# A change to a kernel

A Trainium2 kernel in Tile. Each change is traced through the code before it is run; then its result is given, and at the end why.

## The inputs

From the reference program:

~~~python
D_MODEL = 1024
BATCH = 1
SEQ = 512
DEPTH = 1
CHUNK = 64
HEAD_DIM = 64
N_HEADS_SB = 4
N_HEADS_CH = 8
CONV_CH = 256
CONV_WIDTH = 3
N_PREV_CHUNKS = 8
BAND = (N_PREV_CHUNKS + 1) * CHUNK
REL_CLIP = 128
Q_BLOCK = 128
D_SB = N_HEADS_SB * HEAD_DIM
D_CH = N_HEADS_CH * HEAD_DIM
D_MIX = D_SB + D_CH + CONV_CH
D_IN = 3 * D_SB + 3 * D_CH + 3 * CONV_CH
N_OUT_GROUPS = D_MIX // HEAD_DIM
D_FF = ((8 * D_MODEL // 3 + 255) // 256) * 256
EPS = 1e-6
CONV_CH_2 = D_MODEL
CONV_WIDTH_2 = 31
N_Q_HEADS = 16
N_KV_HEADS = 2
GROUP = N_Q_HEADS // N_KV_HEADS
ATTN_W = N_Q_HEADS * HEAD_DIM
KV_W = N_KV_HEADS * HEAD_DIM
WINDOW = 128
BLOCK = 128
ROPE_THETA = 10000.0
PEER_HEADS = 8
N_KEYS = 128
N_EXPERTS = N_KEYS * N_KEYS
PEER_DKEY = 256
PEER_DHALF = PEER_DKEY // 2
PEER_TOPK = 16
PEER_CHUNK = 128
IN_COLS = 2 * CONV_CH_2 + ATTN_W + 2 * KV_W + 2 * D_MODEL
NEG = -1e30
_drawn_inputs = setup_inputs
def setup_inputs(seed=0):
    out = dict(first_inputs(seed))
    for name, value in second_inputs(seed + 1).items():
        if name != "x":
            out[name + "_2"] = value
    return out
def setup_inputs(seed=0):
    import zlib
    import numpy as np
    out = dict(_drawn_inputs(seed))
    spreads = {}
    factors = {'q_norm_w': 4.404,
     'k_norm_w': 5.506,
     'out_norm_w': 3.567,
     'ffn_norm_w': 4.873,
     'norm1_g_2': 8.0,
     'b_in_2': 8.0,
     'conv_b_2': 64.0,
     'conv_ln_g_2': 64.0,
     'conv_ln_b_2': 64.0,
     'attn_sinks_2': 200.0,
     'norm2_g_2': 64.0,
     'final_g_2': 23.037}
    for name, (base, spread) in spreads.items():
        noise = np.random.default_rng([zlib.crc32(name.encode()), seed]).standard_normal(out[name].shape)
        drawn = base * np.exp(spread * noise) if base else spread * noise
        out[name] = __import__('jax').numpy.asarray(drawn.astype(out[name].dtype))
    for name, factor in factors.items():
        out[name] = (out[name] * factor).astype(out[name].dtype)
    return out
~~~

## The kernel

This version passes the check below. Parts that the changes do not touch are left out, as marked.

~~~python
import math
from itertools import chain
from contextlib import ExitStack
import numpy as np
import concourse.bass as bass
import concourse.tile as tile
from concourse import mybir
F32 = mybir.dt.float32
F32R = mybir.dt.float32r
BF16 = mybir.dt.bfloat16
I32 = mybir.dt.int32
U32 = mybir.dt.uint32
AF = mybir.ActivationFunctionType
ALU = mybir.AluOpType
AX = mybir.AxisListType
PSUM = bass.MemoryType.PSUM
DRAM = bass.MemoryType.DRAM
P = 128
T = 512
D = 1024
KT = 8
NB = 4
EPS = 1e-6
NEG = -1e30
NFF = 22
NOCT = 16
TBB = 5
TUNE = dict(l1=5, sb=2, l2=5, z1=3.5, zk=0.0, w1=3.0, s1=6.0, sk=0.003, p1=3.0, stag=1.0, s2=4.0, p2=2.8, r1=2.5, r2=5.0,
            o2=3.0, cv=1.0, cg=1.7, g=3.0, gy=6.0)
SEQ1 = "v012a3gggggg"
GSP = (2, 4, 6, 8)
CVG = (1, 3, 5)
PRE1 = ((0, 3, 4, 1, 2), (6, 5), (7,))
TC = 16
NTC = T // TC
NRES = 2
VORD = list(range(NOCT - 1, NOCT - 1 - NRES, -1)) + list(range(NOCT - NRES))
PAR = {}
_n = 0
for _name, _w in (("attn_norm", 8), ("out_norm", 8), ("ffn_norm", 8), ("qn", 1), ("kn", 1), ("cw1", 6),
                  ("norm1", 8), ("b_in", 42), ("cw2", 248), ("cb2", 8), ("ln_g", 8), ("ln_b", 8),
                  ("norm2", 8), ("final", 8), ("inv", 1), ("sinks", 16), ("bv", 128), ("rbc", 8)):
    PAR[_name] = (_n, _w)
    _n += _w
NPAR = _n
U_GLU = 24 + 8 + 66
NU_BASE = U_GLU + 42 + 24 + 16
class Merge:
    def __init__(self, **width):
        self.t = 0.0
        self.width = width
        self.active = []
        self.queue = {k: [] for k in width}
    def spawn(self, lane, gen):
        self.queue[lane].append(gen)
        self.fill(lane)
    def fill(self, lane):
        while self.queue[lane] and sum(e[2] == lane for e in self.active) < self.width[lane]:
            self.active.append([self.t, self.queue[lane].pop(0), lane])
    def side(self, lanes=None):
        s = min((e for e in self.active if lanes is None or e[2] in lanes), key=lambda e: e[0])
        self.t = max(self.t, s[0])
        try:
            cost, gap = next(s[1])
        except StopIteration:
            self.active.remove(s)
            self.fill(s[2])
            return
        self.t += cost
        s[0] = self.t + gap
    def drain(self, lanes):
        while any(e[2] in lanes for e in self.active):
            self.side()
    def run(self, gen):
        out = []
        def top():
            out.append((yield from gen))
        for cost in top():
            if isinstance(cost, tuple):
                self.drain(cost)
                continue
            if callable(cost):
                while not cost():
                    self.side()
                continue
            self.t += cost
            while self.active and min(e[0] for e in self.active) <= self.t:
                self.side()
        return out[0]
def body(tc, a, upto=None, auto=False):
    nc = tc.nc
    V, S, G, PE = nc.vector, nc.scalar, nc.gpsimd, nc.tensor
    with ExitStack() as ctx:
        if not auto:
            ctx.enter_context(tc.manual_schedule())
        def mkpool(stack, name, **k):
            return stack.enter_context(tc.tile_pool(name=name, bufs=1, **k))
        cst = mkpool(ctx, "cst")
        wp = mkpool(ctx, "wp")
        hx = mkpool(ctx, "hx")
        ap = mkpool(ctx, "ap")
        def slot(name, dt=F32):
            return ap.tile([P, KT, T], dt, tag="slot", name=name, bufs=2)
        dr = mkpool(ctx, "dr", space=DRAM)
        preload = lambda i: nc.scalar.preload_act_table_set(i)
        xT = cst.tile([P, KT, T], F32, name="xT")
        x_in = a["x_t"].rearrange("p (k t) -> p k t", k=KT)
        par = cst.tile([P, NPAR], F32, name="par")
        nc.scalar.dma_start(par, a["par"])
        nc.sync.dma_start(xT[:, 0:2], x_in[:, 0:2])
        def pc(name, i=0, n=1):
            c = PAR[name][0] + i
            return par[:, c:c + n]
        ones = cst.tile([P, P], F32, name="ones")
        V.memset(ones, 1.0)
        nones = cst.tile([P, P], F32, name="nones")
        V.memset(nones, -1.0)
        half = cst.tile([P, 64], F32, name="half")
        V.memset(half, -0.5)
        ident = cst.tile([P, P], F32, name="ident")
        G.affine_select(ident, ones, pattern=[[1, P]], base=0, channel_multiplier=-1,
                        compare_op=ALU.is_equal, fill=0.0)
        ntri = cst.tile([P, P], F32, name="ntri")
        G.affine_select(ntri, nones, pattern=[[-1, P]], base=0, channel_multiplier=1,
                        compare_op=ALU.is_ge, fill=0.0)
        AHEAD = 2
        NU = NU_BASE + 256
# ... lines 128 to 130 left out
        def src(i):
            if i < NU_BASE:
                return a["w"], i // 2
            i -= NU_BASE
            return (a["u"], i // 2) if i < 128 else (a["v"], (i - 128) // 2)
        def feed(upto_unit):
            upto_unit = min(upto_unit, NU)
            while st["split"] < upto_unit:
                i = st["split"]
                while st["dma"] < min(i + 3, NU):
                    j = st["dma"]
                    t, n = src(j)
                    raws[j // 2] = wp.tile([P, 2, D], F32, tag="raw", name=f"raw{j}", bufs=2)
                    pr_ = t[n].rearrange("p (u c) -> p u c", u=2)
                    if j == 0:
                        for e in range(2):
                            nc.sync.dma_start(raws[0][:, e], pr_[:, e])
                            nc.sync.dma_start(xT[:, 2 + 3 * e:5 + 3 * e], x_in[:, 2 + 3 * e:5 + 3 * e])
                    else:
                        nc.sync.dma_start(raws[j // 2], pr_)
                    st["dma"] += 2
                r = raws[i // 2][:, i % 2, :]
                hi = wp.tile([P, D], F32R, tag="whi", name=f"w{i}h", bufs=3)
                lo = wp.tile([P, D], F32R, tag="wlo", name=f"w{i}l", bufs=3)
# ... lines 155 to 158 left out
        def unit(ahead=AHEAD):
            i = st["use"]
            feed(i + 1 + ahead)
            st["use"] += 1
            return parts.pop(i)
        prod_n = [0]
        cur = [None]
        def prod():
            if prod_n[0] % 8 == 0:
                cur[0] = unit()
            c = (prod_n[0] % 8) * P
            prod_n[0] += 1
            return cur[0][0][:, c:c + P], cur[0][1][:, c:c + P]
        def mm3(out, lh, ll, rh, rl, first, last):
            PE.matmul(out, lh, rl, start=first, stop=False)
            PE.matmul(out, ll, rh, start=False, stop=False)
            PE.matmul(out, lh, rh, start=False, stop=last)
        pps = ExitStack()
        ctx.enter_context(pps)
        psm = mkpool(pps, "psm", space=PSUM)
        ph = ExitStack()
        ctx.enter_context(ph)
        wk = mkpool(ph, "wk")
        NT2 = 48
        def t2(name, dt=F32):
            return wk.tile([P, T], dt, tag="t2", name=name, bufs=NT2)
        def pmm(name):
            return psm.tile([P, T], F32, tag="ps", name=name, bufs=8)
        psd = pmm
        def linear(hs, name):
            o = pmm(name)
            n = len(hs)
            for k in range(n):
                lh, ll = prod()
                mm3(o, lh, ll, hs[k][0], hs[k][1], k == 0, k == n - 1)
                yield 0.65
            return o
        def split(src, name, scale=None, lo_eng=V):
            h, l = t2(name + "h", F32R), t2(name + "l", F32R)
            if scale is None:
                S.activation(h, src, AF.Copy)
                lo_eng.tensor_tensor(l, src, h.bitcast(F32), ALU.subtract)
            else:
                S.activation(h, src, AF.Copy, scale=scale)
                lo_eng.scalar_tensor_tensor(l, src, scale, h.bitcast(F32), ALU.mult, ALU.subtract)
            return h, l
        def sumsq(acc, xk, k, name, E=V):
            if k == 0:
                acc = hx.tile([P, T], F32, tag="acc", name=name + "acc")
                S.activation(acc, xk, AF.Square)
            else:
                sq = t2(f"{name}sq{k}")
                S.activation(sq, xk, AF.Square)
                E.tensor_tensor(acc, acc, sq, ALU.add)
            return acc
        def rms_steps(acc, name, out, gap=0.0):
            yield 0, gap
            s_ = psd(name + "st")
            for b in range(NB):
                PE.matmul(s_[:, b:b + 1], acc[:, b * P:(b + 1) * P], ones[:, 0:1], start=True, stop=True)
            v = hx.tile([P, 2, NB], F32, tag="r4", name=name + "v", bufs=2)
            V.tensor_scalar(v[:, 0], s_[:, :NB], 1.0 / D, EPS, ALU.mult, ALU.add)
            G.tensor_tensor(v[:, 1], v[:, 0], half[:, :NB], ALU.pow)
            yield 0.3, 1.6
            rb = psd(name + "rb")
            for b in range(NB):
                PE.transpose(rb[:, b * P:(b + 1) * P], v[:, 1, b:b + 1].to_broadcast([P, P]), ident)
            r = hx.tile([P, T], F32, tag="rt", name=name + "r", bufs=1)
            S.activation(r, rb, AF.Copy)
            out[:] = [v[:, 1], r]
            yield 0.9, 0.6
        def norm_in(k, wname, nxt):
            if k == 0:
                cur_n[:] = [slot(wname + "h", F32R), slot(wname + "l", F32R)]
            h, l = cur_n[0][:, k], cur_n[1][:, k]
            S.activation(h, xT[:, k, :], AF.Copy, scale=pc(wname, k))
            V.scalar_tensor_tensor(l, xT[:, k, :], pc(wname, k), h.bitcast(F32), ALU.mult, ALU.subtract)
            nxt.append((h, l))
        cur_n = []
        preload("natural_log_exp_and_others")
        tn = TUNE
        mg = Merge(at=tn["l1"], sb=tn["sb"], ln=1, cv=1, cg=1, ls=1, oh=1)
        run = mg.run
        y_tok = [t2(f"y{k}").rearrange("p (b d) -> p b d", b=NB) for k in range(KT)]
        ys = [None] * KT
        def group_norm(g):
            yg = y_tok[g // 2][:, :, (g % 2) * 64:(g % 2) * 64 + 64]
            sq = wk.tile([P, NB, 64], F32, tag="gsq", name=f"gsq{g}", bufs=1)
            S.activation(sq, yg, AF.Square)
            s_ = wk.tile([P, 3, NB], F32, tag="gst", name=f"gst{g}", bufs=4)
            V.tensor_reduce(s_[:, 0], sq, axis=AX.X, op=ALU.add)
            V.tensor_scalar(s_[:, 1], s_[:, 0], 1.0 / 64, EPS, ALU.mult, ALU.add)
            G.tensor_tensor(s_[:, 2], s_[:, 1], half[:, :NB], ALU.pow)
            V.tensor_tensor(yg, yg, s_[:, 2][:, :, None].to_broadcast([P, NB, 64]), ALU.mult)
        def y_transpose(k):
            pt = psd(f"yT{k}")
            for b in range(NB):
                PE.transpose(pt[:, b * P:(b + 1) * P], y_tok[k][:, b, :], ident)
            ys[k] = split(pt, f"ys{k}", scale=pc("out_norm", k))
        Q = {}
        def sb_head(h):
            q, k = Q[f"qa{h // 2}"], Q[f"ka{h // 2}"]
            rows = slice((h % 2) * 64, (h % 2) * 64 + 64)
            wts = {}
            carry = None
            for kb in (3, 2, 1, 0):
                c0 = kb * P
                n = T - c0
                z = psd(f"z{h}{kb}")
                zz = z[:, c0:]
                PE.matmul(zz, k[rows, c0:c0 + P], q[rows, c0:], start=True, stop=True)
                ab = t2(f"ab{h}{kb}")
                S.activation(ab[:, c0:], zz, AF.Abs)
                S.activation(ab[:, c0:], ab[:, c0:], AF.Exp, scale=-1.0)
                S.activation(ab[:, c0:], ab[:, c0:], AF.Ln, bias=1.0)
                sp = t2(f"sp{h}{kb}")
                V.scalar_tensor_tensor(sp[:, c0:], zz, 0.0, ab[:, c0:], ALU.max, ALU.add)
                G.affine_select(sp[:, c0:c0 + P], sp[:, c0:c0 + P], pattern=[[1, P]], base=0,
                                channel_multiplier=-1, compare_op=ALU.is_gt, fill=0.0)
                yield n * 0.00167, tn["z1"] + n * tn["zk"]
                PE.matmul(zz, ntri, sp[:, c0:], start=False, stop=True, skip_group_check=True)
                if carry is not None:
                    PE.matmul(z[:, c0 + P:], nones, carry[:, c0 + P:], start=False, stop=True,
                              skip_group_check=True)
                w = t2(f"w{h}{kb}")
                S.activation(w[:, c0:], zz, AF.Exp)
# ... lines 285 to 287 left out
                if kb:
                    if carry is not None:
                        V.tensor_tensor(sp[:, c0 + P:], sp[:, c0 + P:], carry[:, c0 + P:], ALU.add)
                    carry = sp
                yield n * 0.003, tn["w1"]
            yield 0, 1.0
            o = psd(f"osb{h}")
# ... lines 295 to 306 left out
        def load_tb(h):
            if h < 8:
                tbs[h] = wk.tile([P, 256], F32, tag="tb", name=f"tb{h}", bufs=TBB)
                nc.sync.dma_start(tbs[h], a["tb"][h])
                G.memset(tbs[h][0:64, 192:256], NEG)
        def ch_head(h):
            q, k = qb_t[h // 2], kb_t[h // 2]
            rows = slice((h % 2) * 64, (h % 2) * 64 + 64)
            yield 0, tn["stag"] * (h % 2)
            tb = tbs.pop(h)
            sm = wk.tile([P, 2, NB], F32, tag="sm", name=f"sm{h}", bufs=5)
            for qb in range(NB):
# ... lines 319 to 328 left out
                m = wk.tile([P, 1], F32, tag="m", name=f"m{h}{qb}", bufs=8)
                V.tensor_reduce(m, s[:, :nk], axis=AX.X, op=ALU.max, negate=True)
                S.activation(s[:, :nk], s[:, :nk], AF.Exp, bias=m, accum_out=sm[:, 0, qb:qb + 1])
                yield nk * 0.00167, tn["s1"] + nk * tn["sk"]
                pt = psd(f"pt{h}{qb}")
                for kb in range(qb + 1):
                    PE.transpose(pt[:, kb * P:(kb + 1) * P], s[:, kb * P:(kb + 1) * P], ident)
                pT = t2(f"pT{h}{qb}")
                if qb % 2:
                    S.activation(pT[:, :nk], pt[:, :nk], AF.Copy)
                else:
                    V.tensor_copy(pT[:, :nk], pt[:, :nk])
                yield nk * 0.00167, tn["p1"]
                o = psd(f"och{h}{qb}")
                for kb in range(qb + 1):
# ... lines 344 to 351 left out
            if h % 2:
                yield 0, tn["gy"]
                y_transpose(2 + h // 2)
                yield 0.9, 0
        def conv_side(c, ac):
            yield 0, 6.0
            pt = psd(f"cvt{c}")
            for b in range(NB):
                PE.transpose(pt[:, b * P:(b + 1) * P], ac[:, b * P:(b + 1) * P], ident)
            V.tensor_copy(y_tok[6 + c], pt.rearrange("p (b d) -> p b d", b=NB))
            group_norm(12 + 2 * c)
            group_norm(13 + 2 * c)
            yield 0.9, tn["gy"]
            y_transpose(6 + c)
            yield 0.9, 0
# ... lines 367 to 371 left out
        rr = []
        mg.spawn("ln", rms_steps(acc, "n1", rr, 4.0))
        va = [t2(f"va{i}").rearrange("p (b c) -> p b c", b=2) for i in range(2)]
        qb_t, kb_t, vb = [], [], []
        qkr = wk.tile([P, 2, 8, NB], F32, name="qkr")
        qkw = cst.tile([P, 1], F32, name="qkw")
        V.tensor_tensor(qkw, pc("qn"), pc("kn"), ALU.mult)
        bsel = wk.tile([P, 2], F32, name="bsel")
# ... lines 380 to 395 left out
        def qk_stat(s, i, sq):
# ... lines 397 to 400 left out
            tmp = wk.tile([P, NB, 2], F32, tag="qkv", name=f"qkv{s}{i}", bufs=2)
# ... lines 402 to 416 left out
        def qk_pair(i, sqs):
            yield from qk_stat(0, i, sqs[0])
            yield from qk_stat(1, i, sqs[1])
            for h in (2 * i, 2 * i + 1):
                mg.spawn("at", ch_head(h))
        def block1():
# ... lines 423 to 425 left out
            for x in SEQ1:
                if x == "a":
                    for i, n in enumerate(("qa0", "qa1", "ka0", "ka1")):
                        o = yield from linear(hs, n)
                        if first:
                            yield ("ln",)
                            first = False
                        Q[n] = t2(n)
                        V.scalar_tensor_tensor(Q[n], o, 0.125 if i < 2 else 1.0, rr[1], ALU.mult, ALU.mult)
                    for b, o in enumerate((yield from v_proj(256, "va", hs))):
                        S.activation(va[b // 2][:, b % 2, :], o[:, :256], AF.Copy, scale=rr[0][:, b:b + 1])
                    for h in range(4):
                        mg.spawn("sb", sb_head(h))
                elif x == "v":
                    for b, o in enumerate((yield from v_proj(512, "vb", hs))):
                        if first:
                            yield ("ln",)
                            first = False
                        t = t2(f"vb{b}")
                        S.activation(t, o, AF.Copy, scale=rr[0][:, b:b + 1])
                        vb.append(t)
                elif x in "0123":
# ... lines 448 to 452 left out
                    for s in range(2):
                        o = yield from linear(hs, f"qkb{s}{i}")
                        if first:
                            yield ("ln",)
                            first = False
                        t = t2(f"qk{s}{i}")
# ... lines 459 to 464 left out
                        sqs.append(sq)
                    mg.spawn("ln", qk_pair(i, sqs))
                else:
                    i = len(gs)
                    o = yield from linear(hs, f"g{i}")
# ... lines 470 to 484 left out
                    V.tensor_tensor(ac, ac, gs[c], ALU.mult)
                    mg.spawn("cv", conv_side(c, ac))
            gs.clear()
            npre = 3
            us = [unit(0) for _ in range(npre)]
            pre = [pmm(f"wo{m}") for m in range(npre)]
            for ks in PRE1:
                for k in ks:
                    if ks is PRE1[-1]:
                        yield ("at", "sb", "ln", "cv")
                    yield lambda k=k: ys[k] is not None
                for m in range(npre):
                    for k in ks:
                        c = slice(k * P, (k + 1) * P)
                        mm3(pre[m], us[m][0][:, c], us[m][1][:, c], ys[k][0], ys[k][1], k == PRE1[0][0], k == PRE1[-1][-1])
                        yield 0.65
            us = hs = None
            feed(st["use"] + 2)
            acc = yield from residual(ys, "wo", "ffn_norm", fs, pre)
            ys[:] = [None] * KT
            return acc
        def residual(hs, name, wname, nxt, pre=()):
            acc = None
            for m in range(KT):
                o = pre[m] if m < len(pre) else (yield from linear(hs, f"{name}{m}"))
                V.tensor_tensor(xT[:, m, :], xT[:, m, :], o, ALU.add)
                norm_in(m, wname, nxt)
                acc = sumsq(acc, xT[:, m, :], m, name)
            return acc
        def dump(ts):
            for k in range(KT):
                nc.sync.dma_start(a["dbg"].rearrange("p (k t) -> p k t", k=KT)[:, k], ts[k])
        fs = []
        acc = run(block1())
        if upto == "x1":
            return dump([xT[:, k] for k in range(KT)])
        mg.spawn("ln", rms_steps(acc, "n2", rr, 2.0))
        hid, ns = [], []
        def ffn():
            for i in range(NFF):
                og = yield from linear(fs, f"gate{i}")
                if i == 0:
                    yield ("ln",)
                ou = yield from linear(fs, f"up{i}")
                g_, u_ = t2(f"sg{i}"), t2(f"su{i}")
# ... lines 530 to 533 left out
                hid.append(split(g_, f"hid{i}", lo_eng=G))
            fs.clear()
            return (yield from residual(hid, "down", "norm1", ns))
        cos_t = wk.tile([P, T], F32, name="cos_t")
        sin_t = wk.tile([P, T], F32, name="sin_t")
        hpi = wk.tile([P, 1], F32, name="hpi")
        V.memset(hpi, math.pi / 2)
        def rope_tables():
            pi_ = wk.tile([P, T], I32, tag="t2", name="posi", bufs=NT2)
# ... lines 543 to 548 left out
            c1 = 6.28125
            c2 = float(np.float32(np.floor((2 * math.pi - c1) * 2.0 ** 21) / 2.0 ** 21))
            c3 = float(np.float32(2 * math.pi - c1 - c2))
            for c in (c1, c2, c3):
                V.scalar_tensor_tensor(ang, kf, -c, ang, ALU.mult, ALU.add)
# ... lines 554 to 557 left out
            yield 0, 0
        preload("silu_and_others")
        mg.spawn("at", rope_tables())
        acc = run(ffn())
        hid.clear()
        if upto == "x2":
            return dump([xT[:, k] for k in range(KT)])
        perm = wk.tile([P, P], F32, name="perm")
        V.memset(perm, 0.0)
        for g in range(2):
            c = 64 * g
            V.tensor_scalar(perm[:, c:c + 32], ident[:, c + 32:c + 64], -1.0, None, ALU.mult)
            V.tensor_copy(perm[:, c + 32:c + 64], ident[:, c:c + 32])
        identb = wk.tile([P, P], BF16, name="identb")
        V.tensor_copy(identb, ident)
        band = wk.tile([P, 2, 4 * P], BF16, name="band")
        zb = wk.tile([P, P], BF16, name="zb")
        V.memset(zb, 0.0)
        for c in range(8):
            blk = band[:, c // 4, (c % 4) * P:(c % 4 + 1) * P]
            if c == 0:
                V.memset(blk, NEG)
            elif c % 2 == 0:
                G.affine_select(blk, zb, pattern=[[1, P]], base=0, channel_multiplier=-1,
                                compare_op=ALU.is_gt, fill=NEG)
            else:
                G.affine_select(blk, zb, pattern=[[-1, P]], base=0, channel_multiplier=1,
                                compare_op=ALU.is_ge, fill=NEG)
        nsk = wk.tile([P, 16], F32, name="nsk")
        V.tensor_scalar(nsk, pc("sinks", 0, 16), -1.0, None, ALU.mult)
        onesd = wk.tile([P, P], F32, name="onesd")
        V.memset(onesd, 1.0 / D)
        mg.spawn("ln", rms_steps(acc, "n3", rr, 2.0))
        cys, s1 = [None] * KT, {}
        def conv31(i, u):
            E, e = (G, "g") if i in CVG else (V, "v")
            acc = t2(f"cy{i}")
            w = lambda j: pc("cw2", i * 31 + j)
            E.tensor_scalar(acc, u, w(30), pc("cb2", i), ALU.mult, ALU.add)
            for s in range(1, 31):
                if E is V:
                    V.scalar_tensor_tensor(acc[:, s:], u[:, :T - s], w(30 - s), acc[:, s:], ALU.mult, ALU.add)
                    yield 0, tn["cv"]
                else:
                    t = t2(f"cvt{i}{s}")
                    S.activation(t[:, s:], u[:, :T - s], AF.Copy, scale=w(30 - s))
                    G.tensor_tensor(acc[:, s:], acc[:, s:], t[:, s:], ALU.add)
                    yield 0, tn["cg"]
            cys[i] = acc
            if e in s1:
                E.tensor_tensor(s1[e], s1[e], acc, ALU.add)
            else:
                s1[e] = t2("s1" + e)
                E.tensor_copy(s1[e], acc)
            yield 0, 0.6
        cs = []
        def layer_norm():
            V.tensor_tensor(s1["v"], s1["v"], s1["g"], ALU.add)
            yield 0, 8.0
            mup = psd("mu")
            PE.matmul(mup, onesd, s1["v"], start=True, stop=True)
            mu = s1["g"]
            S.activation(mu, mup, AF.Copy)
            yield 0.9, 0.5
            acc = None
            for i in range(KT):
                (V, G)[i % 2].tensor_tensor(cys[i], cys[i], mu, ALU.subtract)
                acc = sumsq(acc, cys[i], i, "ln")
                yield 0, 0.8
            lr = []
            yield from rms_steps(acc, "ln", lr, 6.0)
            for i in range(KT):
                V.scalar_tensor_tensor(cys[i], cys[i], pc("ln_g", i), lr[1], ALU.mult, ALU.mult)
                S.activation(cys[i], cys[i], AF.Silu, bias=pc("ln_b", i))
                cs.append(split(cys[i], f"cs{i}", lo_eng=(V, G)[i % 2]))
                yield 0, 1.2
            s1.clear()
            cys.clear()
        kt2, v2, q2 = [], [], [None] * KT
        def rope(t, name, put):
            yield 0, tn["r1"]
            rot = psd(name + "rot")
            PE.matmul(rot, perm, t, start=True, stop=True)
            t_ = t2(name + "r")
            G.tensor_tensor(t_, t, cos_t, ALU.mult)
            V.tensor_tensor(t, rot, sin_t, ALU.mult)
            G.tensor_tensor(t_, t_, t, ALU.add)
            put(t_)
            yield 0.9, tn["r2"]
        os_ = [None] * KT
        def swa(i):
            q, k = q2[i], kt2[0]
            oq = t2(f"oq{i}")
            for n, (pr, e) in enumerate(((0, 0), (0, 1), (1, 0), (1, 1))):
                rows = slice(e * 64, e * 64 + 64)
                head = 2 * i + e
                sc = psd(f"w{i}{n}")
                sv = sc.rearrange("p (b k) -> p b k", b=2)
                PE.matmul(sc, identb, band[:, pr], start=True, stop=False, skip_group_check=True)
                for b in range(2):
                    qb = 2 * pr + b
                    k0 = max(qb - 1, 0) * P
                    PE.matmul(sv[:, b, (P if qb == 0 else 0):], q[rows, qb * P:(qb + 1) * P],
                              k[rows, k0:(qb + 1) * P], start=False, stop=True, skip_group_check=True)
                m = wk.tile([P, 6, 2], F32, tag="m2", name=f"m2{i}{n}", bufs=8)
                sink = nsk[:, head:head + 1].to_broadcast([P, 2])
                V.tensor_reduce(m[:, 0], sv, axis=AX.X, op=ALU.max, negate=True)
                V.scalar_tensor_tensor(m[:, 1], m[:, 0], 0.125, sink, ALU.mult, ALU.min)
                V.tensor_tensor(m[:, 2], m[:, 1], sink, ALU.subtract)
                S.activation(m[:, 3], m[:, 2], AF.Exp)
                s = t2(f"p{i}{n}")
                for b in range(2):
                    S.activation(s[:, b * 256:b * 256 + 256], sv[:, b], AF.Exp, scale=0.125, bias=m[:, 1, b:b + 1],
                                 accum_out=m[:, 4, b:b + 1])
                V.tensor_tensor(m[:, 5], m[:, 3], m[:, 4], ALU.add)
                V.reciprocal(m[:, 5], m[:, 5])
                yield 1.1, tn["s2"]
                pt = psd(f"pt2{i}{n}")
                c0 = P if pr == 0 else 0
                for c in range(c0 // P, 4):
                    PE.transpose(pt[:, c * P:(c + 1) * P], s[:, c * P:(c + 1) * P], ident)
                pT = t2(f"pT2{i}{n}")
                if e:
                    S.activation(pT[:, c0:], pt[:, c0:], AF.Copy)
                else:
                    V.tensor_copy(pT[:, c0:], pt[:, c0:])
                yield 0.86, tn["p2"]
                o = psd(f"o2{i}{n}")
                for b in range(2):
                    qb = 2 * pr + b
# ... lines 688 to 690 left out
                                  v2[qb - 1 + c][:, e * 64:(e + 1) * 64], start=c == cs_[0], stop=c == 1)
                V.tensor_tensor(oq.rearrange("p (b e d) -> p b e d", b=NB, e=2)[:, 2 * pr:2 * pr + 2, e],
                                o[:, :P].rearrange("p (b d) -> p b d", b=2),
                                m[:, 5][:, :, None].to_broadcast([P, 2, 64]), ALU.mult)
                yield 0.86, 0.3
            yield 0, tn["o2"]
            pt = psd(f"oT{i}")
            for b in range(NB):
                PE.transpose(pt[:, b * P:(b + 1) * P], oq[:, b * P:(b + 1) * P], ident)
            os_[i] = split(pt, f"os{i}")
            q2[i] = None
            yield 0.9, 0
        def block2():
            mg.width["at"] = tn["l2"]
            o = yield from linear(ns, "k2")
            yield ("ln",)
            kr = t2("kr")
            V.tensor_tensor(kr, o, rr[1], ALU.mult)
            S.activation(kr, kr, AF.Identity, bias=pc("b_in", 24))
            mg.spawn("at", rope(kr, "k2", kt2.append))
            vt = t2("v2")
            for b, o in enumerate((yield from v_proj(128, "v2", ns))):
                V.scalar_tensor_tensor(vt[:, b * P:(b + 1) * P], o[:, :P], rr[0][:, b:b + 1], pc("bv", 0, P),
                                       ALU.mult, ALU.add)
                v2.append(vt[:, b * P:(b + 1) * P])
            gates_ = []
            def some(upto_):
                while len(gates_) < upto_:
                    i = len(gates_)
                    n, base = (("ga", 34), ("gc", 26))[i // 8]
                    o = yield from linear(ns, f"{n}{i % 8}")
                    t = t2(f"{n}{i % 8}")
                    V.tensor_tensor(t, o, rr[1], ALU.mult)
                    gates_.append((t, base + i % 8))
            for i2 in range(0, KT, 2):
                for i in (i2, i2 + 1):
                    o = yield from linear(ns, f"q2{i}")
                    t = t2(f"qr{i}")
                    V.tensor_tensor(t, o, rr[1], ALU.mult)
                    S.activation(t, t, AF.Identity, bias=pc("b_in", 16 + i))
                    def put(r, i=i):
                        q2[i] = r
                    mg.spawn("at", chain(rope(t, f"q2{i}", put), swa(i)))
                us = []
                for i in (i2, i2 + 1):
                    ov = yield from linear(ns, f"val{i}")
                    u = t2(f"u{i}")
                    V.tensor_tensor(u, ov, rr[1], ALU.mult)
                    og = yield from linear(ns, f"gl{i}")
                    sg = t2(f"sgl{i}")
                    V.tensor_tensor(sg, og, rr[1], ALU.mult)
                    us.append((u, sg))
                for i in (i2, i2 + 1):
                    u, sg = us[i - i2]
                    S.activation(sg, sg, AF.Sigmoid, bias=pc("b_in", 8 + i))
                    V.scalar_tensor_tensor(u, u, pc("b_in", i), sg, ALU.add, ALU.mult)
                    mg.spawn("cg" if i in CVG else "cv", conv31(i, u))
                yield from some(GSP[i2 // 2])
            yield from some(16)
            ns.clear()
            yield ("cv", "cg", "at")
            for t, c in gates_[:KT]:
                S.activation(t, t, AF.Sigmoid, bias=pc("b_in", c))
            ga, gc = [g[0] for g in gates_[:KT]], [g[0] for g in gates_[KT:]]
            mg.spawn("ln", layer_norm())
            for i in range(KT):
                o = yield from linear(os_, f"ao{i}")
                V.tensor_tensor(ga[i], ga[i], o, ALU.mult)
            os_.clear()
            yield ("ln",)
            for t, c in gates_[KT:]:
                S.activation(t, t, AF.Sigmoid, bias=pc("b_in", c))
            gates_.clear()
            ms = []
            for i in range(KT):
                oc = yield from linear(cs, f"co{i}")
                t = gc[i]
                V.tensor_tensor(t, t, oc, ALU.mult)
                V.tensor_tensor(t, t, ga[i], ALU.add)
                ga[i] = gc[i] = None
                ms.append(split(t, f"ms{i}"))
            cs.clear()
            return (yield from residual(ms, "wo2", "norm2", hp))
        hp = []
        acc = run(block2())
        if upto == "x3":
            return dump([xT[:, k] for k in range(KT)])
        cos_t = sin_t = None
        ph.close()
        ph = ExitStack()
        h2p = ExitStack()
        h2pool = mkpool(h2p, "h2p", side="right")
        wk = mkpool(ph, "wk2")
        NT2 = 8
        h2 = []
        def norm2():
            h2h = h2pool.tile([P, KT, T], F32R, name="h2h")
            h2l = h2pool.tile([P, KT, T], F32R, name="h2l")
            for k in range(KT):
                t = t2(f"h2n{k}")
                S.activation(t, xT[:, k, :], AF.Copy, scale=pc("norm2", k))
                G.tensor_tensor(t, t, rr[1], ALU.mult)
                S.activation(h2h[:, k], t, AF.Copy)
                G.tensor_tensor(h2l[:, k], t, h2h[:, k].bitcast(F32), ALU.subtract)
                h2.append((h2h[:, k], h2l[:, k]))
                yield 0, 4.0
        iota = wk.tile([P, P], F32, name="iota")
        G.iota(iota, pattern=[[1, P]], base=0, channel_multiplier=0, allow_small_or_imprecise_dtypes=True)
        stop_ = [wk.tile([P, 2, NB, 16], F32, name=f"stop{h}") for h in range(8)]
        itop_ = [wk.tile([P, 2, NB, 16], F32, name=f"itop{h}") for h in range(8)]
        iu = wk.tile([P, NB, 16], U32, name="iu")
        IJG = wk.tile([P, NB, 3, P], F32, name="IJG")
        def top16(vals, idx, x, n):
            V.max(vals[:, 0:8], x)
            V.max_index(idx[:, 0:8], vals[:, 0:8], x)
            V.match_replace(x, vals[:, 0:8], x, -3.0e38)
            V.max(vals[:, 8:16], x)
            V.max_index(idx[:, 8:16], vals[:, 8:16], x)
        def head_lists(h, qs):
            so, io = stop_[h], itop_[h]
            sk = wk.tile([P, 2, P], F32, tag="sk", name=f"skeys{h}", bufs=2)
            nc.sync.dma_start(sk, a["sk"].rearrange("p (l n) -> p l n", l=16)[:, 2 * h:2 * h + 2])
            yield 0, 3.0
            for c in range(2):
                s_ = psd(f"sk{h}{c}")
                for b in range(NB):
                    PE.matmul(s_[:, b * P:(b + 1) * P], qs[c][:, b * P:(b + 1) * P], sk[:, c, :],
                              start=True, stop=True)
                sc = t2(f"skc{h}{c}")
# ... lines 820 to 825 left out
        def head_best(h):
            so, io = stop_[h], itop_[h]
            best = wk.tile([P, 3, NB, 16], F32, tag="best", name=f"best{h}", bufs=2)
            pos = wk.tile([P, 2, NB, 16], U32, tag="pos", name=f"pos{h}", bufs=2)
# ... lines 830 to 836 left out
            ab = wk.tile([P, 2, NB, 16], F32, tag="pab", name=f"pab{h}", bufs=2)
# ... lines 838 to 856 left out
        g_dr = dr.tile([NOCT, P, NTC, 8, TC], F32, name="g_dr")
        a_dr = [dr.tile([P, 8, T], F32, name=f"a_dr{o}") for o in range(NOCT - NRES)]
        def gates():
            for b in range(NB):
# ... lines 861 to 864 left out
                ij = wk.tile([P, 3, P], F32, tag="ij", name=f"ij{b}", bufs=2)
                S.activation(ij, pt[:, :3 * P].rearrange("p (c t) -> p c t", c=3), AF.Copy)
                yield 0.7, 1.0
                def hots(t0):
                    v4 = lambda o: o.rearrange("p (t n) -> p t n", t=4)
                    o0, o1 = t2(f"oi{b}{t0}", F32R), t2(f"oj{b}{t0}")
                    V.tensor_tensor(v4(o0), iota[:, None, :].to_broadcast([P, 4, P]),
                                    ij[:, 0, t0:t0 + 4][:, :, None].to_broadcast([P, 4, P]), ALU.is_equal)
                    for t in range(4):
                        V.tensor_scalar(o1[:, t * P:(t + 1) * P], iota, ij[:, 1, t0 + t:t0 + t + 1],
                                        ij[:, 2, t0 + t:t0 + t + 1], ALU.is_equal, ALU.mult)
                    hl = wk.tile([P, 4, 2, P], F32R, tag="hl", name=f"hl{b}{t0}", bufs=3)
                    S.activation(hl[:, :, 0], v4(o1), AF.Copy)
                    return o0, v4(o1), hl
                def lows(o0, o1, hl):
                    V.tensor_tensor(hl[:, :, 1], o1, hl[:, :, 0].bitcast(F32), ALU.subtract)
# ... lines 881 to 883 left out
                for t0 in range(0, P, 4):
# ... lines 885 to 895 left out
                    if t0 % TC == 0:
                        stage = wk.tile([P, P, TC], F32, tag="stage", name=f"stage{b}{t0}", bufs=2)
# ... lines 898 to 902 left out
                    if t0 % TC == TC - 4:
                        n = (b * P + t0) // TC
                        nc.gpsimd.dma_start(g_dr[:, :, n].rearrange("o i j t -> i o j t"),
                                            stage.rearrange("p (o j) t -> p o j t", o=NOCT))
                    yield 0.43, tn["g"]
            yield 0, 0
        aocts = {}
        def peer_u():
            mg.spawn("ln", rms_steps(acc, "n4", rr, 2.0))
            for h in range(8):
                qs = []
                for c in range(2):
                    o = yield from linear(hp, f"pq{h}{c}")
                    if h + c == 0:
                        yield ("ln",)
                        mg.spawn("ln", norm2())
                    t = t2(f"pqs{h}{c}")
                    V.tensor_tensor(t, o, rr[1], ALU.mult)
                    qs.append(t)
                mg.spawn("ls", head_lists(h, qs))
            yield ("ln",)
            hp.clear()
            cur_n.clear()
            for h in range(8):
                mg.spawn("ls", head_best(h))
            mg.spawn("ls", gates())
            for o in range(NOCT):
# ... lines 930 to 936 left out
                if o < NOCT - NRES:
                    nc.scalar.dma_start(a_dr[o], ao)
                else:
                    aocts[o] = ao
        octs = {}
        def last_phase():
            nonlocal wk, ph, NT2
            ph.close()
            ph = ExitStack()
            ctx.enter_context(ph)
            wk = mkpool(ph, "wk3")
            NT2 = 12
            fetch_g(0)
        def fetch_g(n):
            if n < NOCT:
                go = wk.tile([P, NTC, 8, TC], F32, tag="goct", name=f"goct{n}", bufs=2)
                nc.sync.dma_start(go, g_dr[VORD[n]])
                octs[n] = go
        def fetch_a(n):
            if n < NOCT and VORD[n] not in aocts:
                aocts[VORD[n]] = slot(f"aocv{n}")
                nc.sync.dma_start(aocts[VORD[n]], a_dr[VORD[n]])
        run(peer_u())
        h2.clear()
        h2p.close()
        pps.close()
        psm = mkpool(ctx, "psm3", space=PSUM)
        psd = pmm = lambda name: psm.tile([P, T], F32, tag="acc", name=name, bufs=8)
        acc8 = [psm.tile([P, T], F32, tag="acc", name=f"acc{m}", bufs=8) for m in range(KT)]
        def weighted(n, j):
            ao, go = aocts[VORD[n]], octs[n]
            w = t2(f"wv{n}{j}")
            V.tensor_tensor(w.rearrange("p (c t) -> p c t", c=NTC),
                            ao[:, j].rearrange("p (c t) -> p c t", c=NTC), go[:, :, j, :], ALU.mult)
            return split(w, f"wv{n}{j}") + unit()
        def mix(m, q, first, last):
            wh, wl, vh, vl = q
            c = slice(m * P, (m + 1) * P)
            mm3(acc8[m], vh[:, c], vl[:, c], wh, wl, first, last)
        NLAST = 3
        for n in range(NOCT):
            fetch_g(n + 1)
            fetch_a(n + 1)
            for j in range(8 if n < NOCT - 1 else 8 - NLAST):
                q = weighted(n, j)
                for m in range(KT):
# ... lines 983 to 985 left out
        qs = [weighted(NOCT - 1, j) for j in range(8 - NLAST, 8)]
        sq = None
        for m in range(KT):
            for i, q in enumerate(qs):
                mix(m, q, False, i == NLAST - 1)
            V.tensor_tensor(xT[:, m, :], xT[:, m, :], acc8[m], ALU.add)
            sq = sumsq(sq, xT[:, m, :], m, "fin")
            S.activation(xT[:, m, :], xT[:, m, :], AF.Copy, scale=pc("final", m))
        acc8 = None
        for _ in rms_steps(sq, "fin", rr):
            pass
        out = a["out"].rearrange("p (k t) -> p k t", k=KT)
        for m in range(KT):
            (G if m % 3 == 2 else V).tensor_tensor(xT[:, m, :], xT[:, m, :], rr[1], ALU.mult)
            (nc.sync, nc.scalar)[m % 2].dma_start(out[:, m], xT[:, m, :])
def units_of(w):
    K, M = w.shape
    return list(w.reshape(K // P, P, M // P, P).transpose(2, 0, 1, 3).reshape(-1, 8, P, P)
                .transpose(0, 2, 1, 3).reshape(-1, P, 1024))
def units_nat(w):
    K, M = w.shape
    per = 1024 // M
    return list(w.reshape(K // (P * per), per, P, M).transpose(0, 2, 1, 3).reshape(-1, P, 1024))
def pair(us):
    return np.stack(us).reshape(-1, 2, P, 1024).transpose(0, 2, 1, 3).reshape(-1, P, 2048)
def col(v):
    return np.asarray(v).reshape(-1, P).T
def layout(inp):
    f = {k: np.asarray(v) for k, v in inp.items()}
    w1 = f["w_in"][0]
    us = []
    qb, kb, gb = units_of(w1[:, 768:1280]), units_of(w1[:, 1280:1792]), units_of(w1[:, 2304:3072])
    for x in SEQ1:
        if x == "a":
            us += units_of(w1[:, 0:512]) + units_nat(w1[:, 512:768])
        elif x == "v":
            us += units_nat(w1[:, 1792:2304])
        elif x == "g":
            us.append(gb.pop(0))
        else:
            us += [qb[int(x)], kb[int(x)]]
    us += units_of(f["w_out"][0])
    ga, up = units_of(f["w_gate"][0]), units_of(f["w_up"][0])
    for g, u in zip(ga, up):
        us += [g, u]
    us += units_of(f["w_down"][0])
    hperm = np.stack([np.arange(8), 8 + np.arange(8)], 1).reshape(-1)
    fperm = (hperm[:, None] * 64 + np.arange(64)).reshape(-1)
    w2, b2 = f["w_in_2"][0], f["b_in_2"][0]
    val, gate = units_of(w2[:, :1024]), units_of(w2[:, 1024:2048])
    us += units_of(w2[:, 3072:3200])
    us += units_nat(w2[:, 3200:3328])
    uq = units_of(w2[:, 2048:3072][:, fperm])
    gg = units_of(w2[:, 4352:5376]) + units_of(w2[:, 3328:4352])
    done = 0
    for i in range(0, 8, 2):
        us += [uq[i], uq[i + 1], val[i], gate[i], val[i + 1], gate[i + 1]] + gg[done:GSP[i // 2]]
        done = GSP[i // 2]
    us += gg[done:]
    us += units_of(f["w_attn_o_2"][0][fperm])
    us += units_of(f["w_conv_out_2"][0])
    us += units_of(f["w_out_2"][0])
    us += units_of(f["w_peer_q_2"][0])
    assert len(us) == NU_BASE
    par = np.zeros((P, NPAR), np.float32)
    def put(name, v):
        c, n = PAR[name]
        assert v.shape == (P, n), (name, v.shape)
        par[:, c:c + n] = v
    put("attn_norm", col(f["attn_norm_w"][0]))
    put("out_norm", col(f["out_norm_w"][0]))
    put("ffn_norm", col(f["ffn_norm_w"][0]))
    put("qn", np.tile(f["q_norm_w"][0], 2)[:, None])
    put("kn", np.tile(f["k_norm_w"][0], 2)[:, None])
    put("cw1", f["conv_w"][0].reshape(3, 2, P).transpose(2, 0, 1).reshape(P, 6))
    rb = f["rel_bias"][0]
    put("rbc", np.broadcast_to(rb[:, 256], (P, 8)))
    idx = np.minimum(256 + np.arange(P)[:, None] - np.arange(256)[None, :], 256)
    put("norm1", col(f["norm1_g_2"][0]))
    bq = b2[2048:3072][fperm]
    put("b_in", col(np.concatenate([b2[:2048], bq, b2[3072:]])))
    put("cw2", f["conv_w_2"][0].reshape(31, 8, P).transpose(2, 1, 0).reshape(P, 248))
    put("cb2", col(f["conv_b_2"][0]))
    put("ln_g", col(f["conv_ln_g_2"][0]))
    put("ln_b", col(f["conv_ln_b_2"][0]))
    put("norm2", col(f["norm2_g_2"][0]))
    put("final", col(f["final_g_2"]))
    inv = (10000.0 ** (-(np.arange(32) / 32))).astype(np.float32)
    put("inv", np.tile(inv, 4)[:, None])
    put("sinks", np.broadcast_to(f["attn_sinks_2"][0][hperm], (P, 16)))
    put("bv", np.broadcast_to(b2[3200:3328], (P, 128)))
    u = f["peer_u_2"][0].reshape(P, P, KT, P).transpose(1, 3, 2, 0).reshape(64, 2, P, 1024)
    v = f["peer_v_2"][0].reshape(P, P, D).transpose(1, 0, 2).reshape(NOCT, 8, P, 1024)
    v = v[VORD].reshape(64, 2, P, 1024)
    return dict(
        x_t=f["x"][0].T.reshape(KT, P, T).transpose(1, 0, 2).reshape(P, KT * T),
        w=pair(us), par=par, tb=rb[:, idx],
        u=u.transpose(0, 2, 1, 3).reshape(64, P, 2048), v=v.transpose(0, 2, 1, 3).reshape(64, P, 2048),
        sk=f["peer_sub_keys_2"][0].reshape(16, P, P).transpose(2, 0, 1).reshape(P, 2048),
        pos=f["positions_2"].reshape(1, T),
    )
def kernel(**inputs):
    import concourse.bacc as bacc
    from concourse.bass_utils import run_bass_kernel_spmd
    nc = bacc.Bacc("TRN2", target_bir_lowering=False, num_devices=1)
    arrays, aps = {}, {}
    for name, v in layout(inputs).items():
        v = np.ascontiguousarray(v)
        arrays[f"in_{name}"] = v
        aps[name] = nc.dram_tensor(f"in_{name}", v.shape, mybir.dt.from_np(v.dtype), kind="ExternalInput").ap()
    aps["out"] = nc.dram_tensor("out_t", (P, KT * T), F32, kind="ExternalOutput").ap()
    with tile.TileContext(nc) as tc:
        body(tc, aps)
    r = run_bass_kernel_spmd(nc, [arrays], core_ids=[0])
    got = r.results[0]["out_t"]
    return got.reshape(P, KT, T).transpose(2, 1, 0).reshape(1, T, D)
~~~

## The check

Each version is built for the chip and then run in the instruction-level simulator with its race detector on. The run must end, and the outputs must be finite and agree with the reference within bounds. A version can fail by a data race, a semaphore race, a deadlock, NaN or inf, wrong values, a read of memory that it has not written, or a refusal by the build. The simulator fills memory that was never written with NaN and refuses most reads of bytes that still belong to an earlier tile. Tile gives a tile its slot at its first write; tiles of one tag take their slots in the order in which the code first writes them, while other ready work may be reordered; a deadlock over slots is found when the kernel is built.

## Change 1, to the kernel above

~~~diff
--- before.py
+++ after.py
@@ -26,7 +26,7 @@
 NOCT = 16
 TBB = 5
 TUNE = dict(l1=5, sb=2, l2=5, z1=3.5, zk=0.0, w1=3.0, s1=6.0, sk=0.003, p1=3.0, stag=1.0, s2=4.0, p2=2.8, r1=2.5, r2=5.0,
-            o2=3.0, cv=1.0, cg=1.7, g=3.0, gy=6.0)
+            o2=3.0, np=4, ln=8.0, cv=1.0, cg=1.7, g=3.0, gy=6.0)
 SEQ1 = "v012a3gggggg"
 GSP = (2, 4, 6, 8)
 CVG = (1, 3, 5)
@@ -613,7 +613,7 @@
         cs = []
         def layer_norm():
             V.tensor_tensor(s1["v"], s1["v"], s1["g"], ALU.add)
-            yield 0, 8.0
+            yield 0, tn["ln"]
             mup = psd("mu")
             PE.matmul(mup, onesd, s1["v"], start=True, stop=True)
             mu = s1["g"]
@@ -746,18 +746,20 @@
                     V.scalar_tensor_tensor(u, u, pc("b_in", i), sg, ALU.add, ALU.mult)
                     mg.spawn("cg" if i in CVG else "cv", conv31(i, u))
                 yield from some(GSP[i2 // 2])
-            yield from some(16)
-            ns.clear()
+            yield from some(16 - tn["np"])
             yield ("cv", "cg", "at")
             for t, c in gates_[:KT]:
                 S.activation(t, t, AF.Sigmoid, bias=pc("b_in", c))
-            ga, gc = [g[0] for g in gates_[:KT]], [g[0] for g in gates_[KT:]]
+            ga = [g[0] for g in gates_[:KT]]
             mg.spawn("ln", layer_norm())
             for i in range(KT):
                 o = yield from linear(os_, f"ao{i}")
                 V.tensor_tensor(ga[i], ga[i], o, ALU.mult)
             os_.clear()
+            yield from some(16)
+            ns.clear()
             yield ("ln",)
+            gc = [g[0] for g in gates_[KT:]]
             for t, c in gates_[KT:]:
                 S.activation(t, t, AF.Sigmoid, bias=pc("b_in", c))
             gates_.clear()
@@ -1041,8 +1043,10 @@
     for i in range(0, 8, 2):
         us += [uq[i], uq[i + 1], val[i], gate[i], val[i + 1], gate[i + 1]] + gg[done:GSP[i // 2]]
         done = GSP[i // 2]
-    us += gg[done:]
+    npost = TUNE["np"]
+    us += gg[done:16 - npost]
     us += units_of(f["w_attn_o_2"][0][fperm])
+    us += gg[16 - npost:]
     us += units_of(f["w_conv_out_2"][0])
     us += units_of(f["w_out_2"][0])
     us += units_of(f["w_peer_q_2"][0])
~~~

### Trace

1. The hunks, in order.
   - `TUNE` gains `np=4` and `ln=8.0`.
   - `layer_norm` yields `tn["ln"]` in place of 8.0, the same number.
   - `block2` makes 16-4=12 gates before the drain of `cv`, `cg`, `at`. The other four and `ns.clear()` move behind the eight `ao` linears. `gc` is built after the `ln` drain. Touched: the `ns` halves (tag `slot`), `rr[1]` (pool `hx`, tag `rt`), tag `ps` banks, tag `t2` tiles.
   - `layout` places `gg[12:16]` after the `attn_o` units.

2. Does the weight stream still match? The loop ends with `done = GSP[3]` = 8. The host order is then `gg[8:12]`, 8 `attn_o` units, `gg[12:16]`, 8 `conv_out` units. The device takes `some(12)` (indices 8 to 11), eight `ao{i}`, `some(16)` (12 to 15), then `co{i}`. Each linear uses 8 `prod` calls, one unit. The total is unchanged, so `assert len(us) == NU_BASE` holds.

3. Are the gate lists right? `gates_[:KT]` needs 8 entries and has 12. `gc` and the second Sigmoid loop come after `some(16)`, with 8 entries in `gates_[KT:]`. The bases (34, then 26) follow the index. This closes.

4. Do the `ns` bytes survive? They are slices of the two `slot` tiles made by `norm_in(..., "norm1", ...)`. The next `slot` tiles come in `residual(ms, "wo2", "norm2", hp)`, after `ns.clear()`. Closed by that order.

5. Does `rr[1]` survive? `some` executes `V.tensor_tensor(t, o, rr[1], ALU.mult)`. Here `rr[1]` is the n3 tile made by `hx.tile([P, T], F32, tag="rt", name=name + "r", bufs=1)`. `layer_norm` calls `rms_steps(acc, "ln", lr, 6.0)`, which makes another tile of tag `rt`. One slot serves both. Before the change, the last n3 read (gate 15) was written before `layer_norm` was spawned. Now gates 12 to 15 read it after the `ao` loop. It remains to find where the second tile's write falls.

6. Merge clock, with the spawn at 0. The main line costs 64 × 0.65 = 41.6 for the eight `ao` linears, plus side costs.
   - `layer_norm`, first step at about 0.65, gap 8.0.
   - `mup`: cost 0.9, gap 0.5, at about 9.
   - Eight subtract and square trips, gap 0.8 each. A side step waits for the next main yield, so a trip takes at most about 1.3 and they end between 17 and 21.
   - `rms_steps`: gap 6.0, then the statistics (0.3, gap 1.6), then `rb` and `S.activation(r, rb, AF.Copy)` at about 25 to 30.
   - Eight trips with gap 1.2 reading `lr[1]`, the first about 1.5 later, the last about 36 to 42.

   The `ao` loop ends near 43.7, counting the side costs of 0.9+0.3+0.9. So the `r` write and at least the first `V.scalar_tensor_tensor(cys[i], ..., lr[1], ...)` are written well before gate 12. The margin for the write is more than 10, so rounding does not turn it.

7. Could the n3 tile be released early? `rr` itself keeps its reference in both versions, and the passing code still takes the `rt` slot again for `ln`; so the slot is freed by the completion of the tile's accessors. These accessors now include the four Vector reads of gates 12 to 15.

8. The dependence runs as follows.
   - The Scalar copy into `lnr` needs the `rt` slot, so it waits for the n3 reads of gates 12 to 15.
   - Those reads sit on the Vector queue behind `V.scalar_tensor_tensor(cys[0], ..., lr[1])`, and the body runs under `tc.manual_schedule()` because `auto=False`.
   - That Vector instruction waits for the Scalar copy.

   The Trainium skill's PSUM page gives ScalarE and VectorE queues as strict FIFO, so a gate read cannot pass the blocked instruction. The wait is circular. Scalar also stops: the evacuations and splits behind the copy stay queued.

9. Might reordering rescue it? Gates 12 to 15 do not read `lnr`. The manual schedule is what `kernel` selects, by calling `body(tc, aps)`. Inserting the gates ahead of the copy would mean moving them past the written order on Vector.

10. Remaining places. Tag `r4` has two slots, and `rr[0]` is last read in the `v2` loop, before the change's region. Tag `acc` of `hx` takes its `ln` tile after the n3 statistics were read. Postponing four gate tiles lowers early `t2` use, and the four later ones were live by then before too. None of these adds a fault.

11. The fault met first is the single `rt` slot: its second tile is written in code before the first tile's last reads, which then stand behind the second tile's own readers on Vector. Expected is a slot deadlock found while the kernel is built. A stale-tile refusal would be the alternative only if the slot were handed over early, which step 7 speaks against.

Verdict before the run: it deadlocks (chance of passing: 4 in 100).

### Result

The version deadlocked.

~~~text
DeadlockException: Deadlock detected!
Tile lnr_7805 (needed by I-7806, InstActivation from kernel.py::227) is waiting for a slot of tag 'rt' of pool 'hx' (bufs=1); all of that tag's slots are held by n3r_4874.
Tile raw148_7931 (needed by I-7932, InstDMACopy from kernel.py::150) is waiting for a slot of tag 'raw' of pool 'wp' (bufs=2); all of that tag's slots are held by raw144_7744, raw146_7833.
If the tiles on a line above must be live at the same time, raise bufs= for their tag or give some of them another tag.
  line 1101, in kernel: with tile.TileContext(nc) as tc:
~~~

## Trying a fix

Step 8 found it: `lnr_7805` waits for the one `rt` slot, held by `n3r_4874` until gates 12 to 15, queued behind `lnr`'s Vector readers. `raw148_7931` waiting on `raw144_7744` and `raw146_7833` follows from it. `lnr` needs its own slot; tag `t2` has room.

~~~diff
--- before.py
+++ after.py
@@ -212,5 +212,5 @@
                 E.tensor_tensor(acc, acc, sq, ALU.add)
             return acc
-        def rms_steps(acc, name, out, gap=0.0):
+        def rms_steps(acc, name, out, gap=0.0, mk=None):
             yield 0, gap
             s_ = psd(name + "st")
@@ -224,5 +224,5 @@
             for b in range(NB):
                 PE.transpose(rb[:, b * P:(b + 1) * P], v[:, 1, b:b + 1].to_broadcast([P, P]), ident)
-            r = hx.tile([P, T], F32, tag="rt", name=name + "r", bufs=1)
+            r = mk(name + "r") if mk else hx.tile([P, T], F32, tag="rt", name=name + "r", bufs=1)
             S.activation(r, rb, AF.Copy)
             out[:] = [v[:, 1], r]
@@ -626,5 +626,5 @@
                 yield 0, 0.8
             lr = []
-            yield from rms_steps(acc, "ln", lr, 6.0)
+            yield from rms_steps(acc, "ln", lr, 6.0, t2)
             for i in range(KT):
                 V.scalar_tensor_tensor(cys[i], cys[i], pc("ln_g", i), lr[1], ALU.mult, ALU.mult)
~~~

With `lnr` in `t2`, its Scalar copy no longer waits for the late gates, and `n3r` stays whole until gate 15. No SBUF is added. The risk is the count of 48 `t2` slots: at the last `cs` split 12 gates, 16 `os` halves, 1 `cys`, 16 `cs` halves and `lnr` make 46. The four late gates come after the last `ao` reads, which free the `os` halves. The margin is small but sufficient on this count. Chance of passing: 87 in 100.

The patched version passed the check.

The run confirms that giving the `ln` factor a `t2` tile removes the deadlock with `np=4` kept, in the check's build and simulator; the patched version was not run on a chip. The patch cures the fault and adds no wait between the two factors. It takes one `t2` slot from the Scalar copy into `lnr` to the last read of `lr[1]`. That `raw148_7931` follows from the `rt` wait is likely, not separately shown, and the pass does not prove the count of 46.

## Why change 1 failed

The deciding rule is that one slot stays with its tile until that tile's last accessor, and the next tile's first write waits for it; it comes from `bufs=1` and from how slots are handed over. Before the change, gate 15's read of `rr[1]` was written before `mg.spawn("ln", layer_norm())`. Every n3 read therefore stood on Vector ahead of the readers of `lr[1]`, and the Scalar copy waited only for earlier work.

On a chip. The build stops while the instructions are being ordered, so no program exists and nothing reaches a chip.

The trace in hindsight. Steps 5, 6 and 8 decided it, and they hold. The message confirms the slot and its holder. It answers step 7's question about early release and step 9's about reordering: neither rescued the build. Step 10 holds for the late gates: nothing that it lists became a fault once the `rt` wait was gone. The `raw` wait was not forecast. The clock figures of step 6 are estimates, since the Merge steps were not run line by line; the margin carried them.

To carry over. When a change moves reads of a tile past the spawn of a generator that makes another tile of the same tag, and that tile must take over the first tile's slot, as it must with `bufs=1`, check whether its write is now issued ahead of the moved reads, and whether those reads queue behind that write or behind anything that waits for it, such as the new tile's own readers.
